# Late computation of the second gate, bias rows split before the DRAM round trip, and PSUM and ACT ordering adjustments

A Trainium2 kernel in Tile, reviewed for correctness before it was run.

## The reference

~~~python
import math
import jax, jax.numpy as jnp
from jax import lax
import numpy as np
D_MODEL = 1024
BATCH = 1
SEQ = 256
DEPTH = 1
N_HEADS_A = 8
HEAD_DIM = 64
WIDTH_A = N_HEADS_A * HEAD_DIM
IDX_HEADS = 8
IDX_DIM = 64
TOPK_MAX = 256
N_HEADS_B = 8
WIDTH_B = N_HEADS_B * HEAD_DIM
N_BUCKETS = 32
MAX_DISTANCE = 128
PEER_HEADS = 8
N_KEYS = 128
N_EXPERTS = N_KEYS * N_KEYS
PEER_QDIM = 256
PEER_HALF = PEER_QDIM // 2
PEER_TOPK = 16
Q_BLOCK = 128
TOK_CHUNK = 128
EPS = 1e-6
IN_SPLIT_SIZES = (WIDTH_A, WIDTH_A, WIDTH_A,
                  IDX_HEADS * IDX_DIM, IDX_DIM, IDX_HEADS,
                  WIDTH_B, WIDTH_B, WIDTH_B,
                  D_MODEL, D_MODEL)
IN_WIDTH = 3 * WIDTH_A + IDX_HEADS * IDX_DIM + IDX_DIM + IDX_HEADS + 3 * WIDTH_B + 2 * D_MODEL
kernel_name = "hybrid_dsa_stickbreak_peer_block"
def rmsnorm(x, g):
    xf = x.astype(jnp.float32)
    y = xf * lax.rsqrt(jnp.mean(xf * xf, axis=-1, keepdims=True) + EPS)
    return (y * g.astype(jnp.float32)).astype(x.dtype)
def modulate(h, shift, scale):
    return h * (1 + scale[:, None, :]) + shift[:, None, :]
def t5_bucket(n):
    max_exact = N_BUCKETS // 2
    nf = jnp.maximum(n, 1).astype(jnp.float32)
    large = max_exact + (jnp.log(nf / max_exact) / math.log(MAX_DISTANCE / max_exact)
                         * (N_BUCKETS - max_exact)).astype(jnp.int32)
    large = jnp.minimum(large, N_BUCKETS - 1)
    return jnp.where(n < max_exact, n, large)
def to_blocks(a, nblk):
    b = a.shape[0]
    return a.reshape(b, nblk, Q_BLOCK, *a.shape[2:]).swapaxes(0, 1)
def dsa_attention(q, k, v, qi, ki, wi, rel_bias):
    b, s, h, dh = q.shape
    topk = min(TOPK_MAX, s // 4)
    nblk = s // Q_BLOCK
    key_pos = jnp.arange(s)
    idx_scale = (IDX_DIM ** -0.5) * (IDX_HEADS ** -0.5)
    def one_block(args):
        blk, qb, qib, wib = args
        q_pos = blk * Q_BLOCK + jnp.arange(Q_BLOCK)
        rel = jax.nn.relu(jnp.einsum('bthd,bsd->bths', qib, ki))
        score = jnp.einsum('bths,bth->bts', rel, wib).astype(jnp.float32) * idx_scale
        causal = key_pos[None, :] <= q_pos[:, None]
        score = jnp.where(causal[None], score, -jnp.inf)
        top_score, idx = lax.top_k(score, topk)
        valid = jnp.isfinite(top_score)
        kg = jax.vmap(lambda kk, ii: kk[ii])(k, idx)
        vg = jax.vmap(lambda vv, ii: vv[ii])(v, idx)
        logits = jnp.einsum('bthd,btkhd->bhtk', qb, kg).astype(jnp.float32) * (dh ** -0.5)
        bias = rel_bias[t5_bucket(q_pos[None, :, None] - idx)].astype(jnp.float32)
        logits = logits + jnp.moveaxis(bias, -1, 1)
        logits = jnp.where(valid[:, None], logits, -jnp.inf)
        p = jax.nn.softmax(logits, axis=-1).astype(v.dtype)
        return jnp.einsum('bhtk,btkhd->bthd', p, vg)
    out = lax.map(one_block, (jnp.arange(nblk), to_blocks(q, nblk), to_blocks(qi, nblk), to_blocks(wi, nblk)))
    return out.swapaxes(0, 1).reshape(b, s, h * dh)
def stick_breaking_attention(q, k, v):
    b, s, h, dh = q.shape
    nblk = s // Q_BLOCK
    key_pos = jnp.arange(s)
    def one_block(args):
        blk, qb = args
        q_pos = blk * Q_BLOCK + jnp.arange(Q_BLOCK)
        z = jnp.einsum('bthd,bshd->bhts', qb, k).astype(jnp.float32) * (dh ** -0.5)
        strict = (key_pos[None, :] < q_pos[:, None])[None, None]
        log_beta = jax.nn.log_sigmoid(z)
        log_one_minus = jnp.where(strict, log_beta - z, 0.0)
        suffix = lax.cumsum(log_one_minus, axis=3, reverse=True) - log_one_minus
        a = jnp.where(strict, jnp.exp(log_beta + suffix), 0.0).astype(v.dtype)
        return jnp.einsum('bhts,bshd->bthd', a, v)
    out = lax.map(one_block, (jnp.arange(nblk), to_blocks(q, nblk)))
    return out.swapaxes(0, 1).reshape(b, s, h * dh)
def peer_ffn(h, w_q, sub_keys, u, v):
    t, d = h.shape
    qh = (h @ w_q).reshape(t, PEER_HEADS, 2, PEER_HALF)
    s = jnp.einsum('thcd,hcnd->thcn', qh, sub_keys).astype(jnp.float32)
    s1, i1 = lax.top_k(s[:, :, 0], PEER_TOPK)
    s2, i2 = lax.top_k(s[:, :, 1], PEER_TOPK)
    cand = (s1[..., :, None] + s2[..., None, :]).reshape(t, PEER_HEADS, PEER_TOPK * PEER_TOPK)
    cand_idx = (i1[..., :, None] * N_KEYS + i2[..., None, :]).reshape(t, PEER_HEADS, PEER_TOPK * PEER_TOPK)
    top_s, pos = lax.top_k(cand, PEER_TOPK)
    eidx = jnp.take_along_axis(cand_idx, pos, axis=-1)
    g = jax.nn.softmax(top_s, axis=-1)
    nchunk = t // TOK_CHUNK
    def one_chunk(args):
        hc, ec, gc = args
        pre = jnp.einsum('cd,chkd->chk', hc, u[ec]).astype(jnp.float32)
        coef = (gc * jax.nn.gelu(pre, approximate=False)).astype(h.dtype)
        return jnp.einsum('chk,chkd->cd', coef, v[ec])
    out = lax.map(one_chunk, (h.reshape(nchunk, TOK_CHUNK, d),
                              eidx.reshape(nchunk, TOK_CHUNK, PEER_HEADS, PEER_TOPK),
                              g.reshape(nchunk, TOK_CHUNK, PEER_HEADS, PEER_TOPK)))
    return out.reshape(t, d)
def setup_inputs(seed: int = 0) -> dict:
    key = jax.random.key(seed)
    ks = jax.random.split(key, 20)
    D = D_MODEL
    nrm = jax.random.normal
    x = nrm(ks[0], (BATCH, SEQ, D), jnp.float32)
    c = nrm(ks[1], (BATCH, D), jnp.float32)
    w_ada = nrm(ks[2], (DEPTH, D, 6 * D), jnp.float32) * (0.5 * D ** -0.5)
    b_ada = nrm(ks[3], (DEPTH, 6 * D), jnp.float32) * 0.01
    norm1_g = 1.0 + 0.05 * nrm(ks[4], (DEPTH, D), jnp.float32)
    norm2_g = 1.0 + 0.05 * nrm(ks[5], (DEPTH, D), jnp.float32)
    w_in = nrm(ks[6], (DEPTH, D, IN_WIDTH), jnp.float32) * D ** -0.5
    rel_bias = nrm(ks[7], (N_BUCKETS, N_HEADS_A), jnp.float32) * 0.5
    w_proj_a = nrm(ks[8], (DEPTH, WIDTH_A, D), jnp.float32) * WIDTH_A ** -0.5
    w_proj_b = nrm(ks[9], (DEPTH, WIDTH_B, D), jnp.float32) * WIDTH_B ** -0.5
    w_out = nrm(ks[10], (DEPTH, D, D), jnp.float32) * D ** -0.5
    peer_wq = nrm(ks[11], (DEPTH, D, PEER_HEADS * PEER_QDIM), jnp.float32) * D ** -0.5
    peer_sub_keys = nrm(ks[12], (DEPTH, PEER_HEADS, 2, N_KEYS, PEER_HALF), jnp.float32) * PEER_HALF ** -0.5
    peer_u = nrm(ks[13], (DEPTH, N_EXPERTS, D), jnp.float32) * D ** -0.5
    peer_v = nrm(ks[14], (DEPTH, N_EXPERTS, D), jnp.float32) * PEER_HEADS ** -0.5
    final_g = 1.0 + 0.05 * nrm(ks[15], (D,), jnp.float32)
    return {"x": x, "c": c, "w_ada": w_ada, "b_ada": b_ada, "norm1_g": norm1_g, "norm2_g": norm2_g,
            "w_in": w_in, "rel_bias": rel_bias, "w_proj_a": w_proj_a, "w_proj_b": w_proj_b,
            "w_out": w_out, "peer_wq": peer_wq, "peer_sub_keys": peer_sub_keys, "peer_u": peer_u,
            "peer_v": peer_v, "final_g": final_g}
def reference(x, c, w_ada, b_ada, norm1_g, norm2_g, w_in, rel_bias, w_proj_a, w_proj_b, w_out,
              peer_wq, peer_sub_keys, peer_u, peer_v, final_g):
    b, s, d = x.shape
    offsets = []
    acc = 0
    for size in IN_SPLIT_SIZES[:-1]:
        acc += size
        offsets.append(acc)
    cond = jax.nn.silu(c)
    for l in range(DEPTH):
        mod = (cond @ w_ada[l] + b_ada[l]).reshape(b, 6, d)
        shift1, scale1, gate1, shift2, scale2, gate2 = [mod[:, i] for i in range(6)]
        hn = modulate(rmsnorm(x, norm1_g[l]), shift1, scale1)
        proj = hn @ w_in[l]
        qa, ka, va, qi, ki, wi, qb, kb, vb, ga, gb = jnp.split(proj, offsets, axis=-1)
        hd = (b, s, -1, HEAD_DIM)
        ya = dsa_attention(qa.reshape(hd), ka.reshape(hd), va.reshape(hd),
                           qi.reshape(b, s, IDX_HEADS, IDX_DIM), ki, wi, rel_bias)
        yb = stick_breaking_attention(qb.reshape(hd), kb.reshape(hd), vb.reshape(hd))
        merged = jax.nn.sigmoid(ga) * (ya @ w_proj_a[l]) + jax.nn.sigmoid(gb) * (yb @ w_proj_b[l])
        x = x + gate1[:, None, :] * (merged @ w_out[l])
        hn2 = modulate(rmsnorm(x, norm2_g[l]), shift2, scale2)
        f = peer_ffn(hn2.reshape(b * s, d), peer_wq[l], peer_sub_keys[l], peer_u[l], peer_v[l]).reshape(b, s, d)
        x = x + gate2[:, None, :] * f
    return rmsnorm(x, final_g)
_drawn_inputs = setup_inputs
def setup_inputs(seed=0):
    import zlib
    import numpy as np
    out = dict(_drawn_inputs(seed))
    spreads = {}
    factors = {'b_ada': 5.488, 'norm1_g': 4.382, 'norm2_g': 4.082, 'rel_bias': 3.143}
    for name, (base, spread) in spreads.items():
        noise = np.random.default_rng([zlib.crc32(name.encode()), seed]).standard_normal(out[name].shape)
        drawn = base * np.exp(spread * noise) if base else spread * noise
        out[name] = __import__('jax').numpy.asarray(drawn.astype(out[name].dtype))
    for name, factor in factors.items():
        out[name] = (out[name] * factor).astype(out[name].dtype)
    return out
~~~

## The kernel before

This version passed the check below.

Parts that the change does not touch are left out, as marked.

~~~python
import math
from contextlib import ExitStack, nullcontext
import numpy as np
import concourse.bass as bass
import concourse.tile as tile
from concourse import mybir
F32 = mybir.dt.float32
F32R = mybir.dt.float32r
F16 = mybir.dt.float16
BF = mybir.dt.bfloat16
U32 = mybir.dt.uint32
AF = mybir.ActivationFunctionType
OP = mybir.AluOpType
AX = mybir.AxisListType
PSUM = bass.MemoryType.PSUM
DRAM = bass.MemoryType.DRAM
P = 128
T = 256
D = 1024
ND = 8
EPS = 1e-6
NEG = -3.0e38
GONE = -3.3e38
MASK = -1.0e30
GS = 16384.0
N_BUCKETS = 32
IDX_SCALE = (64 ** -0.5) * (8 ** -0.5)
RAW_AHEAD = 3
SPLIT_AHEAD = 2
VEC0 = 8
TB = 8
VC = 1
KL = 3
VEC_AHEAD = 2
VQ = lambda nc: nc.sync
S0 = 48
BUD = {"topk": 2600, "gates": 2680}
LO = 1180
BQ = 2500
class Halves:
# ... lines 41 to 44 left out
class Stream:
    def __init__(self, tc, pools, items):
        self.tc, self.nc, self.items = tc, tc.nc, items
        self.raw, self.hi, self.lo = pools
        self.raws, self.parts = {}, {}
        self.mark, self.marka = [], []
        self.vec, self.out = None, {"mat": 0, "vec": 0}
        self.il = self.isp = self.ic = 0
        self.share, self.by_dve = True, 0
        self.behind = {}
    def load(self):
        kind, src, _ = self.items[self.il]
        if kind == "vec":
            t = self.vec.tile([P, D], F32, tag="vraw", name="vraw")
            VQ(self.nc).dma_start(t, src)
        else:
            t = self.raw.tile([P, D], F32, tag="raw", name="raw")[:, :src.shape[-1]]
# ... lines 62 to 65 left out
    def split(self):
# ... lines 67 to 76 left out
        else:
            n = raw.shape[-1]
            h = self.hi.tile([P, D], F32R, tag="h", name="wh")[:, :n]
            self.marka.append(nc.scalar.activation(h, raw, AF.Copy).ins)
            l = self.lo.tile([P, D], F32R, tag="l", name="wl")[:, :n]
# ... lines 82 to 89 left out
        self.isp += 1
    def next(self):
        while self.items[self.ic][0] == "vec":
            if self.isp <= self.ic:
# ... lines 94 to 102 left out
def body(tc, A, out, dbg=None):
# ... lines 104 to 106 left out
    pool = lambda name, bufs, stack=enter, **k: stack(tc.tile_pool(name=name, bufs=bufs, reuse_waits="tile", **k))
    def tap(name, t):
        if dbg is not None and name in dbg:
            nc.sync.dma_start(dbg[name], t)
    cst = pool("cst", 1)
    ring = (pool("raw", RAW_AHEAD + 1), pool("hi", SPLIT_AHEAD + 1), pool("lo", SPLIT_AHEAD + 1))
    keep = pool("keep", 1)
    scr = enter(tc.tile_pool(name="scr", bufs=1, space=DRAM))
    mod = cst.tile([P, 48], F32, name="mod")
    par = cst.tile([P, 64], F32, name="par")
    def vec(j, after=None):
        def f(raw):
            vins[j] = nc.vector.tensor_tensor_reduce(raw, raw, cond, 1.0, par[:, j:j + 1], OP.mult, OP.add,
                                                     accum_out=mod[:, j:j + 1]).ins
            if after and rstd:
                after()
        return ("vec", A["ada"][j], f)
    V = nc.vector
    rstd, vins, hins, xins, yins = [], {}, [], [], []
    items = []
    for dt in range(ND):
        items += [vec(dt), vec(8 + dt, (lambda d: lambda: make_hn(d))(dt))]
        items += [("mat", A["w1"][dt, h], V) for h in range(2)]
    late = [vec(j) for j in range(16, 48)]
    k = 0
    for nm, n in (("w2", 29), ("wpa", 4), ("wpb", 4), ("wout", 8), ("wq", 16)):
        for i in range(n):
            items.append(("mat", A[nm][i], None if nm == "wq" and i > 2 else V))
            k += 1
            while late and (32 - len(late)) * (45 - VEC0) < 32 * (k - VEC0):
                items.append(late.pop(0))
    assert not late
    for kind in "uv":
        for i in range(P):
            items.append(("mat", A[kind][i], V if kind == "v" else None))
    S = Stream(tc, ring, items)
    ident = cst.tile([P, P], F32, name="ident")
    ones = cst.tile([P, P], F32, name="ones")
    nc.vector.memset(ones, 1.0)
    nc.gpsimd.affine_select(ident, ones, pattern=[[-1, P]], base=0, channel_multiplier=1,
                            compare_op=OP.is_equal, fill=0.0)
    epsc = cst.tile([P, 1], F32, name="epsc")
    nc.vector.memset(epsc, EPS)
    identb = cst.tile([P, P], BF, name="identb")
    nc.gpsimd.tensor_copy(identb, ident)
    zb = cst.tile([P, P], BF, name="zb")
    nc.vector.memset(zb, 0.0)
    dmask = cst.tile([P, P], BF, name="dmask")
    nc.gpsimd.affine_select(dmask, zb, pattern=[[1, P]], base=0, channel_multiplier=-1,
                            compare_op=OP.is_gt, fill=MASK)
    iota = cst.tile([P, P], F32, name="iota")
    nc.gpsimd.iota(iota, pattern=[[1, P]], base=0, channel_multiplier=0, allow_small_or_imprecise_dtypes=True)
    hh = keep.tile([P, ND, T], F32R, name="hh")
    hl = keep.tile([P, ND, T], F32R, name="hl")
    x2s = ExitStack()
    x2 = pool("x2p", 1, x2s.enter_context).tile([P, ND, T], F32, name="x2")
    mixs = ExitStack()
    mix = pool("mix", 1, mixs.enter_context)
    mw = pool("mw", 2, mixs.enter_context)
    S.vec = pool("vraw", VEC_AHEAD + 1, mixs.enter_context)
    cond = mix.tile([P, D], F32, name="cond")
    low = mix.tile([P, P], F32, tag="ki2", name="low")
    nc.gpsimd.affine_select(low, ones, pattern=[[-1, P]], base=0, channel_multiplier=1,
                            compare_op=OP.is_gt, fill=0.0)
    flip32 = mix.tile([P, P], F32, tag="wiT", name="flip32")
    nc.gpsimd.affine_select(flip32, ones, pattern=[[1, P]], base=1 - P, channel_multiplier=1,
                            compare_op=OP.is_equal, fill=0.0)
    flip = mix.tile([P, P], F32R, name="flip")
    nc.gpsimd.tensor_copy(flip, flip32)
    lowr = mix.tile([P, P], F32R, name="lowr")
    nc.gpsimd.tensor_copy(lowr, low)
    onesr = mix.tile([P, P], F32R, name="onesr")
    nc.gpsimd.tensor_copy(onesr, ones)
    tc.keep_in_program_order(nc.scalar.preload_act_table(AF.Sigmoid))
    crow = mix.tile([1, D], F32, tag="q4", name="crow")
    nc.sync.dma_start(crow, A["c"])
    for i in range(0, ND, 2):
        nc.sync.dma_start(x2[:, i:i + 2], A["xT"][:, i:i + 2])
    relb = mix.tile([N_BUCKETS, 8], F32, name="relb")
    oneh = mw.tile([N_BUCKETS, 384], F32, tag="ex", name="oneh")
# ... lines 187 to 190 left out
    def rstd_of(ps, table, after=None, first=None):
        n = ps.shape[-1]
        v, s = [mw.tile([P, T], F32, tag=t, name=t)[:, :n] for t in ("b4a", "b4b")]
        r = mix.tile([P, T], F32, tag="ki2", name="rr")[:, :n]
        with tc.issue_after(table):
            nc.scalar.activation(r, ps, AF.Ln, bias=epsc, scale=1.0 / D)
        with tc.issue_after(after) if after else nullcontext():
            nc.vector.tensor_scalar(v, ps, 1.0 / D, EPS, op0=OP.mult, op1=OP.add)
        xins.append(nc.scalar.activation(r, r, AF.Exp, scale=-0.5).ins)
        if first is not None:
            S.mark.append(nc.gpsimd.tensor_mul(first, first, r).ins)
        nc.vector.tensor_mul(s, r, r)
        nc.vector.scalar_tensor_tensor(s, s, -0.5, v, op0=OP.mult, op1=OP.mult)
        if first is not None:
            nc.vector.scalar_tensor_tensor(first, s, 1.5, first, op0=OP.add, op1=OP.mult)
        nc.vector.scalar_tensor_tensor(r, s, 1.5, r, op0=OP.add, op1=OP.mult)
        return r
    def norm(dt, ts, r, g, shift):
        y = xr[:, dt, ts]
        if r is not None:
            yins.append(nc.vector.scalar_tensor_tensor(y, x2[:, dt, ts], g, r, op0=OP.mult, op1=OP.mult).ins)
        hins.append(nc.scalar.activation(hh[:, dt, ts], y, AF.Identity, bias=shift).ins)
        nc.vector.scalar_tensor_tensor(hl[:, dt, ts], y, shift, hh[:, dt, ts].bitcast(F32), op0=OP.add,
                                       op1=OP.subtract)
    def three(ps, wh, wl, xh, xl, start, stop, **k):
        nc.tensor.matmul(ps, wh, xh, start=start, stop=False, **k)
        nc.tensor.matmul(ps, wh, xl, start=False, stop=False, **k)
        nc.tensor.matmul(ps, wl, xh, start=False, stop=stop, **k)
    xr = mix.tile([P, ND, T], F32, tag="b8", name="xr")
    g1 = cst.tile([P, 16], F32, name="g1")
    bias = mix.tile([P, 8, T], F32, tag="d8", name="bias")
    brow = scr.tile([8, 384], F32, name="brow")
    def make_hn(dt):
        g, shift = g1[:, dt:dt + 1], mod[:, dt:dt + 1]
        gain = par[:, 48 + dt:49 + dt]
        nc.scalar.activation(g, mod[:, 8 + dt:9 + dt], AF.Identity, scale=gain, bias=gain)
        if dt == 0:
            norm(dt, slice(0, T), rstd[0], g, shift)
            return
        y = mw.tile([P, T], F32, tag="b4b", name="y")
        nc.scalar.activation(hh[:, dt], xr[:, dt], AF.Identity, scale=g, bias=shift)
        nc.scalar.activation(y, xr[:, dt], AF.Identity, scale=g, bias=shift)
        S.behind[4 * dt + 3] = nc.vector.tensor_sub(hl[:, dt], y, hh[:, dt].bitcast(F32)).ins
    p0s = ExitStack()
    p0 = pool("p0", 1, p0s.enter_context, space=PSUM)
    sq = mix.tile([P, ND, T], F32, tag="a8", name="sq")
    cb = [p0.tile([P, 512], F32, name=f"cb{i}") for i in range(2)]
    ss = p0.tile([P, 512], F32, name="ss")
    rb = p0.tile([P, 512], F32, name="rb")
    done = [None]
    def on_pe(*a, **k):
        with tc.issue_after(done[0]) if done[0] else nullcontext():
            done[0] = nc.tensor.matmul(*a, **k).ins
    for i in range(2):
        on_pe(cb[i], ones[:1], crow[:, i * 512:(i + 1) * 512], start=True, stop=True)
    on_act = None
    def act(*a, **k):
        nonlocal on_act
        with tc.issue_after(on_act) if on_act else nullcontext():
            on_act = nc.scalar.activation(*a, **k).ins
    hs = [slice(0, 512), slice(512, 1024)]
    for i in range(2):
        for k in (4 * i, 4 * i + 2):
            act(sq[:, k:k + 2], x2[:, k:k + 2], AF.Square)
        act(cond[:, hs[i]], cb[i], AF.Sigmoid)
    table = preload()
    nc.gpsimd.tensor_add(sq[:, :2], sq[:, :2], sq[:, 2:4])
    on_dve = None
    def dve(f, *a):
        nonlocal on_dve
        with tc.issue_after(on_dve) if on_dve else nullcontext():
            on_dve = f(*a).ins
    dve(nc.vector.tensor_mul, cond[:, hs[0]], cond[:, hs[0]], cb[0])
    dve(nc.vector.tensor_add, sq[:, 4:6], sq[:, 4:6], sq[:, 6:8])
    dve(nc.vector.tensor_add, sq[:, :2], sq[:, :2], sq[:, 4:6])
    dve(nc.vector.tensor_add, sq[:, 0], sq[:, 0], sq[:, 1])
    dve(nc.vector.tensor_mul, cond[:, hs[1]], cond[:, hs[1]], cb[1])
    on_pe(ss[:, :T], ones, sq[:, 0], start=True, stop=True)
    on_pe(rb[:8, :384], relb, oneh, start=True, stop=True)
    for _ in range(2):
        S.split()
    rstd.append(rstd_of(ss[:, :T], table, vins[0]))
    make_hn(0)
    with tc.issue_after(xins[-1]), tc.issue_after(yins[-1]):
        S.split()
        nc.vector.tensor_tensor(xr[:, 1:], x2[:, 1:], rstd[0][:, None, :].to_broadcast([P, ND - 1, T]), op=OP.mult)
        for _ in range(2):
            S.split()
    rbs = mw.tile([8, 384], F32, tag="ex", name="rbs")
    with tc.issue_after(hins[-1]):
        nc.scalar.activation(rbs, rb[:8, :384], AF.Copy)
    nc.gpsimd.dma_start(brow, rbs)
    p0s.close()
    p1s = ExitStack()
    p1 = pool("p1", 1, p1s.enter_context, space=PSUM)
    acc = [p1.tile([P, 512], F32, name=f"a{i}") for i in range(8)]
    for dt in range(ND):
        for half in range(2):
            wh, wl = S.next()
            for jj in range(8):
                j = half * 8 + jj
                three(acc[j // 2][:, (j % 2) * T:(j % 2 + 1) * T], wh[:, jj * P:(jj + 1) * P],
                      wl[:, jj * P:(jj + 1) * P], hh[:, dt], hl[:, dt], dt == 0 and j % 2 == 0, dt == ND - 1,
                      skip_group_check=True)
    qi = mix.tile([P, 4, T], F32, tag="q4", name="qi")
    qa = mix.tile([P, 4, T], F32, name="qa")
    ka = mix.tile([P, 4, T], F32, name="ka")
    qb = mix.tile([P, 4, T], F32, name="qb")
    kb = mix.tile([P, 4, T], F32, name="kb")
    ki2 = mix.tile([P, T], F32, name="ki2")
    wiT = mix.tile([P, T], F32, name="wiT")
# ... lines 302 to 304 left out
    nc.scalar.activation(wiT[64:], acc[2][64:, :T], AF.Copy)
    nc.sync.dma_start(ki2[64:], ki2[:64])
    nc.scalar.activation(qa[:, 0], acc[2][:, T:], AF.Copy, scale=0.125)
    nc.vector.tensor_copy(c3(qi, 2), acc[1])
# ... lines 309 to 316 left out
    yh = [mix.tile([P, 4, T], F32R, name="yh0"), None]
    yl = [mix.tile([P, 4, T], F32R, name="yl0"), None]
    psm = pool("psm", 2, space=PSUM)
    pats = ExitStack()
    pat = pool("pat", 6, pats.enter_context, space=PSUM)
    at = lambda: pat.tile([P, 512], F32, tag="at", name="at")
    va = mix.tile([P, 2, 512], F32, name="va")
    vb = mix.tile([P, 2, 512], F32, name="vb")
    gate = [mix.tile([P, 8, T], F32, tag="b8", name="gateA"), mix.tile([P, 8, T], F32, tag="c8", name="gateB")]
    madd = [mix.tile([P, T], BF, name=f"madd{i}") for i in range(2)]
    def attention():
        brev = mix.tile([P, 8, T], F32, tag="c8", name="brev")
        nc.sync.dma_start(brev, bass.AP(tensor=brow[:].tensor, offset=brow[:].offset,
                                        ap=[[1, P], [384, 8], [1, T]]))
        wi = mix.tile([P, 2, 8], F32, name="wi")
        w = at()
        for tt in range(2):
            nc.tensor.transpose(w[:, tt * 64:tt * 64 + 64], wiT[64:, tt * P:(tt + 1) * P], ident[64:, 64:])
        nc.vector.tensor_copy(wi, w[:, :P].rearrange("p (a b) -> p a b", a=2)[:, :, :8])
        yield
        rels = {}
        for tt in (1, 0):
            n = (tt + 1) * P
            rel = mix.tile([P, 8, n], F32, tag="a8" if tt else "r4", name=f"rel{tt}")
            rels[tt] = rel
            per = 512 // n
            for h0 in range(0, 8, 2 * per):
                for e in range(2):
                    s = at()
                    r = slice(64 * e, 64 * e + 64)
                    for k in range(per):
                        nc.tensor.matmul(s[:, k * n:(k + 1) * n], qi[r, h0 // 2 + k, tt * P:(tt + 1) * P], ki2[r, :n],
                                         start=True, stop=True)
                    nc.scalar.activation(rel[:, h0 + e:h0 + 2 * per:2], s.rearrange("p (a b) -> p a b", a=per),
                                         AF.Relu)
                yield
        for tt in (1, 0):
            n = (tt + 1) * P
            rel = rels[tt]
            sc = mw.tile([P, T], F32, tag="b4a", name="isc")[:, :n]
            nc.vector.tensor_scalar(sc, rel[:, 0], wi[:, tt, 0:1], 0.0, op0=OP.mult, op1=OP.add)
            for h in range(1, 8):
                nc.vector.scalar_tensor_tensor(sc, rel[:, h], wi[:, tt, h:h + 1], sc, op0=OP.mult, op1=OP.add)
            nc.vector.tensor_scalar(sc, sc, IDX_SCALE, None, op0=OP.mult)
            sm = mw.tile([P, T], F32, tag="b4b", name="ism")[:, :n]
            nc.gpsimd.affine_select(sm, sc, pattern=[[-1, n]], base=tt * P, channel_multiplier=1,
                                    compare_op=OP.is_ge, fill=NEG)
            yield
            m8 = mw.tile([P, 8], F32, name="m8")
# ... lines 366 to 369 left out
                    yield
            mk = mw.tile([P, T], BF, name="mk")[:, :n]
            nc.vector.tensor_scalar(mk, sm, GONE, MASK, op0=OP.not_equal, op1=OP.mult)
            nc.gpsimd.affine_select(madd[tt][:, :n], mk, pattern=[[-1, n]], base=tt * P, channel_multiplier=1,
                                    compare_op=OP.is_ge, fill=MASK)
            yield
            if tt == VC:
                b2 = mix.tile([P, 8, T], F32R, tag="b8", name="b2")
                bparts = ((yh[0], yl[0]), (b2[:, :4], b2[:, 4:]))
                for i, (bh, bl) in enumerate(bparts):
                    b = brev[:, 4 * i:4 * i + 4]
                    with tc.issue_after(S.marka[-1]):
                        nc.scalar.activation(bh, b, AF.Copy)
                        nc.gpsimd.tensor_sub(bl, b, bh.bitcast(F32))
        tap("madd", madd[1])
        for h in range(0, 8, 2):
            fl = at()
            for k, part in enumerate(bparts[h // 4]):
                nc.tensor.matmul(fl, flip, c3(part, h % 4), start=k == 0, stop=k == 1)
            nc.scalar.activation(bias[:, h:h + 2].rearrange("p a b -> p (a b)"), fl, AF.Copy)
        units = [(tt, q) for tt in (1, 0) for q in range(2)]
        L, Pm = {}, {}
        def a1(i):
            tt, q = units[i]
            n, off = (tt + 1) * P, (1 - tt) * P
            lt = [at(), at()]
            heads = [(r, e) for r in range(2) for e in range(2)]
            for r, e in heads:
                rr, hp = slice(64 * r, 64 * r + 64), 2 * q + e
                on_pe(lt[r][:, e * T:e * T + n], qa[rr, hp, tt * P:(tt + 1) * P], ka[rr, hp, :n],
                      start=e == 0, stop=False, skip_group_check=True)
            for r, e in heads:
                on_pe(lt[r][:, e * T:e * T + n], identb, madd[tt][:, :n], start=False, stop=True,
                      skip_group_check=True)
            lg = mw.tile([P, 4, T], F32, tag="b4a", name="lg")
            st = mw.tile([P, 16], F32, name="st")
            for k in range(4):
                e, r = divmod(k, 2)
                nc.vector.tensor_tensor_reduce(lg[:, k, :n], lt[r][:, e * T:e * T + n], bias[:, 4 * q + k, off:off + n],
                                               1.0, NEG, OP.add, OP.max, accum_out=st[:, k:k + 1])
            nc.vector.tensor_scalar(st[:, 4:8], st[:, 0:4], -1.0, None, op0=OP.mult)
            for k in range(4):
                nc.scalar.activation(lg[:, k, :n], lg[:, k, :n], AF.Exp, bias=st[:, 4 + k:5 + k],
# ... lines 413 to 417 left out
        def a2(i):
# ... lines 419 to 421 left out
            pt = mw.tile([P, 8, P], F32, tag="b4b", name="pt")
# ... lines 423 to 446 left out
        Z, E = {}, {}
        yh[1] = mix.tile([P, 4, T], F32R, tag="q4", name="yh1")
        yl[1] = mix.tile([P, 4, T], F32R, tag="r4", name="yl1")
        def b1(hp):
            lb = mw.tile([P, 2, 384], F32, tag="b4a", name="lb")
            ex = mw.tile([P, 2, 384], F32, name="ex")
            lm = mw.tile([P, 2, 384], F32, tag="ex", name="lm")
# ... lines 454 to 467 left out
            lh = mw.tile([P, 2, 384], F32R, tag="b4b", name="lh")
            nc.scalar.activation(lh, lm, AF.Copy)
            ll = mix.tile([P, 2, 384], F32R, name="ll")
            nc.vector.tensor_sub(ll, lm, lh.bitcast(F32))
            Z[hp] = (lb, (lh, ll))
        def b2(hp):
            lb, parts = Z.pop(hp)
            s0, s1 = at(), at()
# ... lines 476 to 532 left out
    mm = lambda: psm.tile([P, 512], F32, tag="mm", name="mm")
# ... lines 534 to 558 left out
    m1 = mix.tile([P, ND, T], F32, tag="a8", name="m1")
    ml = [mix.tile([P, 4, T], F32R, tag=t, name=f"ml{t}") for t in ("qa", "ka")]
# ... lines 561 to 569 left out
    tap("yA", yh[0].bitcast(F32))
    tap("yB", yh[1].bitcast(F32))
    mh = mix.tile([P, ND, T], F32R, tag="d8", name="mh")
    for i in range(4):
        wh, wl = S.next()
        o = mm()
        for jj in range(2):
            col_piece(wh, wl, 4, yh[1], yl[1], o[:, jj * T:(jj + 1) * T], jj)
        m = mw.tile([P, 512], F32, tag="ex", name="m")
        for a, b in ((0, 1), (1, 2)) if i == 3 else ((0, 2),):
# ... lines 580 to 584 left out
            nc.vector.tensor_sub(f(ml[i // 2], 2 * i % 4), m[:, c], f(mh, 2 * i).bitcast(F32))
    nc.vector.scalar_tensor_tensor(g1[:, 8:], mod[:, 32:40], 1.0, par[:, 56:64], op0=OP.add, op1=OP.mult)
    mlk = Halves(ml)
    table = preload()
    ss = at()
    sq = mix.tile([P, ND, T], F32, tag="c8", name="sq2")
    xr = mix.tile([P, ND, T], F32, tag="b8", name="xr2")
    def residual(i, o):
        nc.vector.scalar_tensor_tensor(x2[:, i], o[:, :T], mod[:, 16 + i:17 + i], x2[:, i], op0=OP.mult, op1=OP.add)
        nc.scalar.activation(sq[:, i], x2[:, i], AF.Square)
        if 0 < i < ND - 1:
            nc.gpsimd.tensor_add(sq[:, 0], sq[:, 0], sq[:, i])
    two = [(S.next(), mm()) for _ in range(2)]
    for ks in (range(6), range(6, ND)):
        for (wh, wl), o in two:
            for k in ks:
                three(o[:, :T], wh[:, k * P:(k + 1) * P], wl[:, k * P:(k + 1) * P], mh[:, k], mlk[:, k], k == 0,
                      k == ND - 1)
    for i, (_, o) in enumerate(two):
        residual(i, o)
    for i in range(2, ND):
        wh, wl = S.next()
        o = mm()
        col_piece(wh, wl, ND, mh, mlk, o[:, :T], 0)
        residual(i, o)
    xscr = scr.tile([2, P, D], F32, name="xscr")
    gscr = scr.tile([8, P], F32, name="gscr")
    xts = mix.tile([P, 4, 512], F32, tag="a8", name="xts")
    def ordered(*a, **k):
        with tc.issue_after(done[0]):
            done[0] = nc.tensor.transpose(*a, **k).ins
    def turned(q, tt, d0, behind=None):
        tp = at()
        for e in range(4):
            ordered(tp[:, e * P:(e + 1) * P], x2[:, d0 + e, tt * P:(tt + 1) * P], ident)
        with tc.issue_after(behind) if behind else nullcontext():
            nc.scalar.activation(xts[:, q], tp, AF.Copy)
    turned(0, 0, 0)
    turned(1, 1, 0)
    for j in (0, ND - 1):
        on_pe(ss[:, :T], ones, sq[:, j], start=j == 0, stop=j > 0)
    nc.gpsimd.tensor_scalar(xr[:, 0], x2[:, 0], g1[:, 8:9], 0.0, op0=OP.mult, op1=OP.add)
    r = rstd_of(ss[:, :T], table, first=xr[:, 0])
    exp = xins[-1]
    for dt in range(ND):
        norm(dt, slice(0, T), r if dt else None, g1[:, 8 + dt:9 + dt], mod[:, 24 + dt:25 + dt])
    tap("x2", x2)
    tp = at()
    ordered(tp[:8, :P], mod[:, 40:48], ident)
    gr = mw.tile([8, P], F32, tag="ex", name="gr")
    with tc.issue_after(exp):
        nc.scalar.activation(gr, tp[:8, :P], AF.Copy)
    turned(2, 0, 4, exp)
    turned(3, 1, 4, exp)
    with tc.issue_after(S.mark[-1]):
        nc.gpsimd.dma_start(gscr, gr)
        for q, (tt, d0) in enumerate(((0, 0), (1, 0), (0, 512), (1, 512))):
            nc.gpsimd.dma_start(xscr[tt, :, d0:d0 + 512], xts[:, q])
    pats.close()
    mixs.close()
    x2s.close()
    scs = ExitStack()
    sps = pool("sps", 4, scs.enter_context, space=PSUM)
    main = pool("main", 1)
    Xlo = main.tile([P, S0, T], F32, name="Xlo")
    iota2 = main.tile([P, P, 2], F16, name="iota2")
    i1T = main.tile([P, T], F16, name="i1T")
    i2T = main.tile([P, T], F16, name="i2T")
    gh = main.tile([P, T], F16, name="gh")
    gl = main.tile([P, T], F16, name="gl")
    tks = ExitStack()
    tk = pool("tk", 1, tks.enter_context)
    tw = pool("tw", 2, tks.enter_context)
    ix = [[tk.tile([P, P], F32, name=f"ix{tt}{k}") for k in range(3)] for tt in range(2)]
    sk = [tk.tile([P, D], F32, name=f"sk{i}") for i in range(2)]
    for i in range(2):
        nc.gpsimd.dma_start(sk[i], A["sk"][i])
    V1 = [tk.tile([P, 8, 16], F32, name=f"V1{i}") for i in range(2)]
    V2 = [tk.tile([P, 8, 16], F32, name=f"V2{i}") for i in range(2)]
    I1 = [tk.tile([P, 8, 16], U32, name=f"I1{i}") for i in range(2)]
    I2 = [tk.tile([P, 8, 16], U32, name=f"I2{i}") for i in range(2)]
    TV = [tk.tile([P, 8, 16], F32, name=f"TV{i}") for i in range(2)]
    TP = [tk.tile([P, 8, 16], U32, name=f"TP{i}") for i in range(2)]
    scores = {}
    def top16(src, n, v, ix):
        tmp = tw.tile([P, P], F32, name="tmp")[:, :n]
# ... lines 671 to 675 left out
    NC = 88
    row0 = tk.tile([P, 16, P], BF, name="row0")
    col = tk.tile([P, 16, P], BF, name="col")
    r1 = tk.tile([P, 16], F32, name="r1")
    r2 = tk.tile([P, 16], F32, name="r2")
# ... lines 681 to 684 left out
    def lookup(sel, table, op, vals, o):
        eq = tk.tile([P, 16, P], BF, name="eq")
# ... lines 687 to 700 left out
    def turn(tt):
        tp = sps.tile([P, 512], F32, tag="s", name="tp")
# ... lines 703 to 707 left out
        gt = tk.tile([P, P], F32, name=f"gt{tt}")
# ... lines 709 to 711 left out
    def topk():
        cands = []
        for h in range(8):
# ... lines 715 to 722 left out
            if h % 4 == 3:
                hs = slice(h - 3, h + 1)
                for tt in range(2):
                    cand = tk.tile([P, 4, NC], F32, name=f"cand{h}{tt}")
# ... lines 727 to 740 left out
        nc.scalar.activation(col, iota[:, :16, None].to_broadcast([P, 16, P]), AF.Copy)
        nc.scalar.activation(iota2, iota[:, :, None].to_broadcast([P, P, 2]), AF.Copy)
        es = []
        for tt in range(2):
            e = tw.tile([P, 8, 16], F32, name="e")
            nc.vector.tensor_tensor(e, TV[tt], TV[tt][:, :, 0:1].to_broadcast([P, 8, 16]), op=OP.subtract)
            es.append(e)
        for tt in range(2):
# ... lines 749 to 751 left out
            c = tw.tile([P, P], F32, name="c")
            nc.vector.tensor_copy(by(c), kh(TP[tt]))
            cb = tw.tile([P, P], BF, name="cb")
            nc.vector.tensor_copy(cb, c)
            dv = tw.tile([P, 16, 8], BF, name="dv")
            i1 = tw.tile([P, 8, 16], F32, name="i1")
# ... lines 758 to 761 left out
            yield 1500
            yield from lookup(cb, row0, OP.is_ge, dv, ix[tt][0])
            if tt:
                turn(0)
            else:
                for a in es:
                    nc.scalar.activation(a, a, AF.Exp)
            m = [tw.tile([P, 8, 16], U32, name=f"m{n}") for n in (7, 3)]
            f = [tw.tile([P, P], F32, name=f"f{n}") for n in (7, 3)]
            for q, n in enumerate((7, 3)):
                nc.vector.tensor_scalar(m[q], TP[tt], n, None, op0=OP.bitwise_and)
                nc.vector.tensor_copy(by(f[q]), kh(m[q]))
            yield 900
            nc.vector.tensor_sub(f[1], f[1], f[0])
            nc.vector.scalar_tensor_tensor(f[1], c, 40.0, f[1], op0=OP.is_ge, op1=OP.mult)
            nc.vector.tensor_add(f[1], f[1], f[0])
            nc.vector.tensor_sub(f[1], f[1], c)
            nc.vector.scalar_tensor_tensor(f[1], c, 16.0, f[1], op0=OP.is_ge, op1=OP.mult)
            nc.vector.tensor_add(cb, f[1], c)
            l2 = tw.tile([P, 16, 8], BF, name="l2")
# ... lines 782 to 784 left out
            sm = tw.tile([P, 8], F32, name="sm")
            nc.vector.tensor_reduce(sm, e, op=OP.add, axis=AX.X)
            nc.vector.reciprocal(sm, sm)
            nc.vector.tensor_tensor(by(ix[tt][2]), kh(e), sm[:, None, :].to_broadcast([P, 16, 8]), op=OP.mult)
            yield 600
        yield 3000
        turn(1)
        yield 400
    X, late = [(Xlo, 0, S0)], {}
    state = {"left": 0.0, "done": 0, "gated": 0}
    def slot(i):
        t, a, _ = X[i >= S0]
        return t[:, i - a]
    def gates():
        prev = None
        for t0 in range(0, T + TB, TB):
            cur = None
            if t0 < T:
# ... lines 803 to 806 left out
                o1, oh, ol = [late["oneb"].tile(shape, F16, name=f"o{k}") for k in range(3)]
# ... lines 808 to 814 left out
            if prev:
                o1, o2, tb = prev
                gp = late["gps"].tile([P, TB, P], F32, tag="g", name="gp")
# ... lines 818 to 850 left out
    def score(h):
        sp = sps.tile([P, 512], F32, tag="s", name="sp")
        for tt in range(2):
            for c in range(2):
                nc.tensor.matmul(sp[:, (tt * 2 + c) * P:(tt * 2 + c + 1) * P], qs[c][:, tt * P:(tt + 1) * P],
                                 sk[h // 4][:, ((h % 4) * 2 + c) * P:((h % 4) * 2 + c + 1) * P], start=True, stop=True)
        s = tk.tile([P, 4, P], F32, name=f"s{h}")
        nc.scalar.activation(s.rearrange("p a b -> p (a b)"), sp, AF.Copy)
        scores[h] = s
    for j in range(16):
        n = S.by_dve
        wh, wl = S.next()
        o = sps.tile([P, 512], F32, tag="s", name="oj") if 0 < j < 3 else mm()
        col_piece(wh, wl, ND, hh, hl, o[:, :T], 0)
        if j % 2 == 0 and j > 0:
            score(j // 2 - 1)
        q = tw.tile([P, T], F32, tag=f"q{j % 2}", name=f"q{j % 2}")
# ... lines 868 to 871 left out
    def u_tile(i):
        wh, wl = S.next()
        o = mm()
        col_piece(wh, wl, ND, hh, hl, o[:, :T], 0)
        t0, x = state["gated"], slot(i)
        if t0 < T:
            nc.scalar.activation(x[:, t0:], o[:, t0:T], AF.Gelu)
        if t0:
            g = late["gel"].tile([P, T], F32, name="g")
            nc.scalar.activation(g[:, :t0], o[:, :t0], AF.Gelu)
            nc.vector.tensor_mul(x[:, :t0], g[:, :t0], x[:, :t0])
        state["done"] = i + 1
    gst, stage = ExitStack(), "topk"
    def to_gates():
        tks.close()
        scs.close()
        X.append((pool("X", 1).tile([P, P - S0, T], F32, name="Xhi"), S0, P - S0))
        late["gel"] = pool("gel", 2)
        late["oneb"] = pool("oneb", 2, gst.enter_context)
        late["gps"] = pool("gps", 2, gst.enter_context, space=PSUM)
    def coef(i):
        c = slot(i)
        ch = late["work"].tile([P, T], F32R, name="ch")
        nc.scalar.activation(ch, c, AF.Copy)
        cl = late["work"].tile([P, T], F32R, name="cl")
        nc.vector.tensor_sub(cl, c, ch.bitcast(F32))
        return ch, cl
    def to_second():
        gst.close()
        late["work"] = pool("work", 3)
    for i in range(P):
        if stage == "topk" and i == S0:
            while run(bg, 3000):
                pass
            bg, stage = None, "between"
        if stage == "between":
            to_gates()
            bg, stage = gates(), "gates"
        if i == P - 1:
            if bg is not None:
                while run(bg, 3000):
                    pass
                to_second()
# ... lines 915 to 917 left out
        if i == P - 1:
            tc.keep_in_program_order(nc.scalar.preload_act_table(AF.Sqrt))
        if bg is not None and not run(bg, BUD[stage] - LO * (S.by_dve - n)):
            if stage == "topk":
                bg, stage = None, "between"
            else:
                bg, stage = None, "second"
                to_second()
    acp = pool("acp", 1, space=PSUM)
    accs = [acp.tile([P, 512], F32, name=f"acc{q}") for q in range(4)]
    def v_part(i, cc, wt, q):
        (ch, cl), (wh, wl) = cc, wt
        ts, half = slice(q // 2 * P, q // 2 * P + P), slice(q % 2 * 512, q % 2 * 512 + 512)
        for k, (a, b) in enumerate(((ch, wh), (ch, wl), (cl, wh))):
            nc.tensor.matmul(accs[q], a[:, ts], b[:, half], start=i == 0 and k == 0, stop=i == 127 and k == 2,
                             skip_group_check=True)
    def v_tile(i, cc, wt):
        (ch, cl), (wh, wl) = cc, wt
        for tt in range(2):
            ts = slice(tt * P, (tt + 1) * P)
            for k, (a, b) in enumerate(((ch, wh), (ch, wl), (cl, wh))):
                for half in range(2):
                    nc.tensor.matmul(accs[tt * 2 + half], a[:, ts], b[:, half * 512:(half + 1) * 512],
                                     start=i == 0 and k == 0, stop=i == 127 and k == 2, skip_group_check=True)
    held = []
    for i in range(P):
        cc = nextc
        if i + 1 < P:
            nextc = coef(i + 1)
        if i < P - KL:
            v_tile(i, cc, S.next())
        else:
            held.append((i, cc, S.next()))
    wide = lambda a, n: Xlo[:, a:a + n].rearrange("p a b -> p (a b)")
    xt, g2, fg = [wide(0, 4), wide(4, 4)], wide(8, 4), wide(12, 4)
    nc.sync.dma_start(g2, gscr.rearrange("a b -> (a b)")[None, :].to_broadcast([P, D]))
    for tt in range(2):
        nc.sync.dma_start(xt[tt], xscr[tt])
    nc.sync.dma_start(fg, A["fg"].to_broadcast([P, D]))
    st = late["work"].tile([P, 2, 8], F32, name="fst")
    for tt in range(2):
        y = [wide(16 + 4 * tt + 2 * i, 2) for i in range(2)]
        for i in range(2):
            for args in held:
                v_part(*args, tt * 2 + i)
            nc.vector.tensor_mul(y[i], accs[tt * 2 + i], g2[:, hs[i]])
            nc.vector.tensor_add(y[i], y[i], xt[tt][:, hs[i]])
            nc.scalar.activation(wide(24 + 4 * tt + 2 * i, 2), y[i], AF.Square, accum_out=st[:, tt, i:i + 1])
            eng = nc.vector if tt and i else nc.gpsimd
            eng.tensor_mul(xt[tt][:, hs[i]], y[i], fg[:, hs[i]])
        a = st[:, tt]
# ... lines 969 to 987 left out
def pack(i):
    C = np.ascontiguousarray
    f = {k: np.asarray(v) for k, v in i.items()}
    A = {}
# ... lines 992 to 1017 left out
def kernel(**inputs):
# ... lines 1019 to 1022 left out
    for name, a in pack(inputs).items():
        arrays[f"in_{name}"] = a
        aps[name] = nc.dram_tensor(f"in_{name}", a.shape, mybir.dt.from_np(a.dtype), kind="ExternalInput").ap()
    o = nc.dram_tensor("out_0_dram", (T, D), F32, kind="ExternalOutput").ap()
# ... lines 1027 to 1031 left out
~~~

## The change

The last eight conditioning columns (gate2) leave the early vector stream and are computed during the second expert pass, from a copy of `cond` saved in DRAM and reloaded. The relative-bias rows are split into high and low F32R parts while still `[8, 384]`, so the expanded windows arrive by DMA already split and the large copies and subtractions in attention go away. The first two output-projection tiles use the attention PSUM pool, and the two softmax exponentials are queued behind the latest Gelu. The aim is less DMA and vector work in the crowded first part, with unchanged arithmetic.

~~~diff
--- before.py
+++ after.py
@@ -26,12 +26,13 @@
 N_BUCKETS = 32
 IDX_SCALE = (64 ** -0.5) * (8 ** -0.5)
 RAW_AHEAD = 3
 SPLIT_AHEAD = 2
-VEC0 = 8
+VEC0, VEC1, NL = 8, 37, 24
 TB = 8
 VC = 1
 KL = 3
+GATE0 = 8
 VEC_AHEAD = 2
 VQ = lambda nc: nc.sync
 S0 = 48
 BUD = {"topk": 2600, "gates": 2680}
@@ -126,15 +127,15 @@
     items = []
     for dt in range(ND):
         items += [vec(dt), vec(8 + dt, (lambda d: lambda: make_hn(d))(dt))]
         items += [("mat", A["w1"][dt, h], V) for h in range(2)]
-    late = [vec(j) for j in range(16, 48)]
+    late = [vec(j) for j in range(16, 40)]
     k = 0
     for nm, n in (("w2", 29), ("wpa", 4), ("wpb", 4), ("wout", 8), ("wq", 16)):
         for i in range(n):
             items.append(("mat", A[nm][i], None if nm == "wq" and i > 2 else V))
             k += 1
-            while late and (32 - len(late)) * (45 - VEC0) < 32 * (k - VEC0):
+            while late and (NL - len(late)) * (VEC1 - VEC0) < NL * (k - VEC0):
                 items.append(late.pop(0))
     assert not late
     for kind in "uv":
         for i in range(P):
@@ -154,9 +155,9 @@
     dmask = cst.tile([P, P], BF, name="dmask")
     nc.gpsimd.affine_select(dmask, zb, pattern=[[1, P]], base=0, channel_multiplier=-1,
                             compare_op=OP.is_gt, fill=MASK)
     iota = cst.tile([P, P], F32, name="iota")
-    nc.gpsimd.iota(iota, pattern=[[1, P]], base=0, channel_multiplier=0, allow_small_or_imprecise_dtypes=True)
+    iotas = nc.gpsimd.iota(iota, pattern=[[1, P]], base=0, channel_multiplier=0, allow_small_or_imprecise_dtypes=True).ins
     hh = keep.tile([P, ND, T], F32R, name="hh")
     hl = keep.tile([P, ND, T], F32R, name="hl")
     x2s = ExitStack()
     x2 = pool("x2p", 1, x2s.enter_context).tile([P, ND, T], F32, name="x2")
@@ -218,9 +219,9 @@
         nc.tensor.matmul(ps, wl, xh, start=False, stop=stop, **k)
     xr = mix.tile([P, ND, T], F32, tag="b8", name="xr")
     g1 = cst.tile([P, 16], F32, name="g1")
     bias = mix.tile([P, 8, T], F32, tag="d8", name="bias")
-    brow = scr.tile([8, 384], F32, name="brow")
+    brow = [scr.tile([8, 384], F32R, name=f"brow{i}") for i in range(2)]
     def make_hn(dt):
         g, shift = g1[:, dt:dt + 1], mod[:, dt:dt + 1]
         gain = par[:, 48 + dt:49 + dt]
         nc.scalar.activation(g, mod[:, 8 + dt:9 + dt], AF.Identity, scale=gain, bias=gain)
@@ -268,8 +269,11 @@
     on_pe(ss[:, :T], ones, sq[:, 0], start=True, stop=True)
     on_pe(rb[:8, :384], relb, oneh, start=True, stop=True)
     for _ in range(2):
         S.split()
+    cscr = scr.tile([1, D], F32, name="cscr")
+    with tc.issue_after(iotas):
+        nc.gpsimd.dma_start(cscr, cond[:1])
     rstd.append(rstd_of(ss[:, :T], table, vins[0]))
     make_hn(0)
     with tc.issue_after(xins[-1]), tc.issue_after(yins[-1]):
         S.split()
@@ -278,9 +282,14 @@
             S.split()
     rbs = mw.tile([8, 384], F32, tag="ex", name="rbs")
     with tc.issue_after(hins[-1]):
         nc.scalar.activation(rbs, rb[:8, :384], AF.Copy)
-    nc.gpsimd.dma_start(brow, rbs)
+    rbh, rbl = [mw.tile([8, 384], F32R, tag=f"rb{i}", name=f"rb{i}") for i in range(2)]
+    with tc.issue_after(hins[-1]):
+        nc.scalar.activation(rbh, rbs, AF.Copy)
+    nc.gpsimd.tensor_sub(rbl, rbs, rbh.bitcast(F32))
+    for part, row in zip((rbh, rbl), brow):
+        nc.gpsimd.dma_start(row, part)
     p0s.close()
     p1s = ExitStack()
     p1 = pool("p1", 1, p1s.enter_context, space=PSUM)
     acc = [p1.tile([P, 512], F32, name=f"a{i}") for i in range(8)]
@@ -324,11 +333,14 @@
     vb = mix.tile([P, 2, 512], F32, name="vb")
     gate = [mix.tile([P, 8, T], F32, tag="b8", name="gateA"), mix.tile([P, 8, T], F32, tag="c8", name="gateB")]
     madd = [mix.tile([P, T], BF, name=f"madd{i}") for i in range(2)]
     def attention():
-        brev = mix.tile([P, 8, T], F32, tag="c8", name="brev")
-        nc.sync.dma_start(brev, bass.AP(tensor=brow[:].tensor, offset=brow[:].offset,
-                                        ap=[[1, P], [384, 8], [1, T]]))
+        b2 = mix.tile([P, 8, T], F32R, tag="b8", name="b2")
+        bparts = ((yh[0], yl[0]), (b2[:, :4], b2[:, 4:]))
+        for i in range(2):
+            for part, row in zip(bparts[i], brow):
+                nc.gpsimd.dma_start(part, bass.AP(tensor=row[:].tensor, offset=row[:].offset + 4 * i * 384,
+                                                  ap=[[1, P], [384, 4], [1, T]]))
         wi = mix.tile([P, 2, 8], F32, name="wi")
         w = at()
         for tt in range(2):
             nc.tensor.transpose(w[:, tt * 64:tt * 64 + 64], wiT[64:, tt * P:(tt + 1) * P], ident[64:, 64:])
@@ -372,16 +384,8 @@
             nc.vector.tensor_scalar(mk, sm, GONE, MASK, op0=OP.not_equal, op1=OP.mult)
             nc.gpsimd.affine_select(madd[tt][:, :n], mk, pattern=[[-1, n]], base=tt * P, channel_multiplier=1,
                                     compare_op=OP.is_ge, fill=MASK)
             yield
-            if tt == VC:
-                b2 = mix.tile([P, 8, T], F32R, tag="b8", name="b2")
-                bparts = ((yh[0], yl[0]), (b2[:, :4], b2[:, 4:]))
-                for i, (bh, bl) in enumerate(bparts):
-                    b = brev[:, 4 * i:4 * i + 4]
-                    with tc.issue_after(S.marka[-1]):
-                        nc.scalar.activation(bh, b, AF.Copy)
-                        nc.gpsimd.tensor_sub(bl, b, bh.bitcast(F32))
         tap("madd", madd[1])
         for h in range(0, 8, 2):
             fl = at()
             for k, part in enumerate(bparts[h // 4]):
@@ -593,9 +597,9 @@
         nc.vector.scalar_tensor_tensor(x2[:, i], o[:, :T], mod[:, 16 + i:17 + i], x2[:, i], op0=OP.mult, op1=OP.add)
         nc.scalar.activation(sq[:, i], x2[:, i], AF.Square)
         if 0 < i < ND - 1:
             nc.gpsimd.tensor_add(sq[:, 0], sq[:, 0], sq[:, i])
-    two = [(S.next(), mm()) for _ in range(2)]
+    two = [(S.next(), at()) for _ in range(2)]
     for ks in (range(6), range(6, ND)):
         for (wh, wl), o in two:
             for k in ks:
                 three(o[:, :T], wh[:, k * P:(k + 1) * P], wl[:, k * P:(k + 1) * P], mh[:, k], mlk[:, k], k == 0,
@@ -628,17 +632,11 @@
     exp = xins[-1]
     for dt in range(ND):
         norm(dt, slice(0, T), r if dt else None, g1[:, 8 + dt:9 + dt], mod[:, 24 + dt:25 + dt])
     tap("x2", x2)
-    tp = at()
-    ordered(tp[:8, :P], mod[:, 40:48], ident)
-    gr = mw.tile([8, P], F32, tag="ex", name="gr")
-    with tc.issue_after(exp):
-        nc.scalar.activation(gr, tp[:8, :P], AF.Copy)
     turned(2, 0, 4, exp)
     turned(3, 1, 4, exp)
     with tc.issue_after(S.mark[-1]):
-        nc.gpsimd.dma_start(gscr, gr)
         for q, (tt, d0) in enumerate(((0, 0), (1, 0), (0, 512), (1, 512))):
             nc.gpsimd.dma_start(xscr[tt, :, d0:d0 + 512], xts[:, q])
     pats.close()
     mixs.close()
@@ -764,9 +762,10 @@
             if tt:
                 turn(0)
             else:
                 for a in es:
-                    nc.scalar.activation(a, a, AF.Exp)
+                    with tc.issue_after(state["gelu"]):
+                        state["gelu"] = nc.scalar.activation(a, a, AF.Exp).ins
             m = [tw.tile([P, 8, 16], U32, name=f"m{n}") for n in (7, 3)]
             f = [tw.tile([P, P], F32, name=f"f{n}") for n in (7, 3)]
             for q, n in enumerate((7, 3)):
                 nc.vector.tensor_scalar(m[q], TP[tt], n, None, op0=OP.bitwise_and)
@@ -874,9 +873,9 @@
         o = mm()
         col_piece(wh, wl, ND, hh, hl, o[:, :T], 0)
         t0, x = state["gated"], slot(i)
         if t0 < T:
-            nc.scalar.activation(x[:, t0:], o[:, t0:T], AF.Gelu)
+            state["gelu"] = nc.scalar.activation(x[:, t0:], o[:, t0:T], AF.Gelu).ins
         if t0:
             g = late["gel"].tile([P, T], F32, name="g")
             nc.scalar.activation(g[:, :t0], o[:, :t0], AF.Gelu)
             nc.vector.tensor_mul(x[:, :t0], g[:, :t0], x[:, :t0])
@@ -898,8 +897,11 @@
         return ch, cl
     def to_second():
         gst.close()
         late["work"] = pool("work", 3)
+        late["row"] = pool("row", 1)
+        late["cond"] = late["row"].tile([P, D], F32, name="cond2")
+        nc.sync.dma_start(late["cond"], cscr.to_broadcast([P, D]))
     for i in range(P):
         if stage == "topk" and i == S0:
             while run(bg, 3000):
                 pass
@@ -938,10 +940,23 @@
             for k, (a, b) in enumerate(((ch, wh), (ch, wl), (cl, wh))):
                 for half in range(2):
                     nc.tensor.matmul(accs[tt * 2 + half], a[:, ts], b[:, half * 512:(half + 1) * 512],
                                      start=i == 0 and k == 0, stop=i == 127 and k == 2, skip_group_check=True)
-    held = []
+    held, row = [], None
     for i in range(P):
+        j, step = divmod(i - GATE0, 10)
+        if 0 <= j < ND and step == 0:
+            row = late["row"].tile([P, D], F32, name="row")
+            nc.sync.dma_start(row, A["ada"][40 + j])
+        if 0 <= j < ND and step == 5:
+            nc.vector.tensor_tensor_reduce(row, row, late["cond"], 1.0, par[:, 40 + j:41 + j], OP.mult, OP.add,
+                                           accum_out=mod[:, 40 + j:41 + j])
+        if i == GATE0 + 10 * ND:
+            tp = mm()
+            nc.tensor.transpose(tp[:8, :P], mod[:, 40:48], ident)
+            gr = late["work"].tile([8, P], F32, name="gr")
+            nc.scalar.activation(gr, tp[:8, :P], AF.Copy)
+            nc.gpsimd.dma_start(gscr, gr)
         cc = nextc
         if i + 1 < P:
             nextc = coef(i + 1)
         if i < P - KL:
~~~

## The check

The check is the build for the chip, then a run in the instruction-level simulator with its race detector on. The run must end, and the outputs must be finite and agree with the reference within bounds. The ways it can end:

A. it passes
B. a data race: two accesses to the same memory (SBUF, PSUM or DRAM) that nothing orders, a PSUM bank conflict among them
C. a semaphore race: a wait that different increments can meet, or an increment or clear that is not ordered with a wait and can change what the wait sees
D. deadlock or hang: instructions wait on each other for ever, whether the build finds the cycle, the simulator stops, or the run times out
E. NaN or inf turns up in an output or on the way
F. wrong values: finite, but they differ from the reference by more than the check allows
G. a read of memory that was never written or still holds another tile's data, or an access out of bounds
H. the build refuses the kernel: no space, an operand or instruction that the hardware rules do not allow, or a check of the builder such as low-precision accumulation
I. the chip stops the program with an error

## The review, before the run

**SBUF space in the second pass (least trusted).** `to_second` now adds pool `row`, and `work` gains `gr`. Bytes per partition, from the visible tiles:
- `cst` about 2,848, the ring 40,960 and `keep` 16,384.
- `main` 51,712, `Xhi` 81,920 and `gel` 2,048. The running sum is 195,872.
- `work` with three buffers: `ch` and `cl` 6,144, `gr` 1,536, `fst` 192.
- `row` and `cond2`: 8,192.

The total is 211,936. The SBUF page of the Trainium skill gives 224 KiB less 16 KiB of descriptor scratch, which is 212,992. It fits by about 1 KiB, provided the omitted tail adds no large `work` tile. The visible tail keeps its big operands in `Xlo` through `wide`.

**SBUF space in the mixing phase.** `rb0` and `rb1` in `mw` cost 2 × 2 × 1,536 = 6,144. The visible tiles sum to about 196,000 with them, leaving roughly 16 KB for omitted tiles.

**F32R through DRAM.** `brow` is now two F32R tiles. The DMA page of the Trainium skill says a float32r destination always counts as a cast and needs the GpSimd queue. Both `nc.gpsimd.dma_start(row, part)` and the window loads use that queue. The values are already rounded, so a second rounding changes nothing. The high and low parts equal the old ones element by element.

**Window indices.** The largest offset for `i = 1` is 1536 + 127 + 3·384 + 255 = 3070, below 3072. The destinations `yh[0]`, `yl[0]` and the halves of `b2` match how `bparts[h // 4]` is read. The later `def b2` rebinds the name only after the slices are taken.

**Slot order on `b8` and `c8`.** `xr` has its last reads in `make_hn(7)`, inside the w1 stream. `b2` is written when attention starts and `gateA` later, so the order stays `xr`, `b2`, `gateA`. Removing `brev` only loosens `c8`.

**Vector stream.** With 24 items over k = 8..37, `vec(39)` is appended at k = 36, after `wpb` tile 2. `S.next()` for `wpb` tile 3 must pass it, so `mod[:, 32:40]` is written before `g1[:, 8:]` reads it. `assert not late` holds.

**gate2.** `cond` is complete before the `cscr` DMA is traced, and the DRAM tile orders the later reload. `divmod(i - GATE0, 10)` gives loads at i = 8, 18, …, 78 and reductions at 13, …, 83. The transpose at i = 88 follows all eight. For i < 8, j is −1 and excluded. `row` has one slot, and each load follows the previous reduction in program order, so no cycle forms. The `par` and `mod` columns match the old `vec(j)`. `gscr` is written well before the final `g2` load.

**PSUM.** In the second pass `psm` takes two banks and `acp` four. `tp = mm()` therefore lies outside the open accumulators, and only `tp[:8, :P]` is written and read. In the output projection, `two`, the four `turned` tiles and `ss` make seven tiles over six `at` slots. The first `o` is released by `residual` before the seventh tile is needed.

**Exp behind Gelu.** `state["gelu"]` must exist before the exponentials are traced. They follow all eight heads, and the shown loop scores only heads 0 to 6. Head 7 can be scored only after it, and the first `u_tile` has `gated` = 0, so it sets the key. The exact place where the generator is driven is omitted, but heads, candidates and the first lookup exceed one budget. The edge points only to earlier ACT work.

**DRAM ordering.** `brow` is now written and read on one queue. Both ends are tracked tiles, so a completion wait is expected rather than reliance on queue order.

**Cold spots.** `cond2` waits on the sync queue for `oneb` memory, which only earlier-traced work holds. Reads of `mod[:, 40:48]` before the late pass are gone from the visible code.

A 0.71, B 0.04, C 0.01, D 0.06, E 0.01, F 0.04, G 0.02, H 0.10, I 0.01

Forecast: A

## The result

The version passed the check. It also gave the right result on a Trainium2 chip.

## An earlier try

An earlier version of this change read memory that it had not written, or went out of bounds:

~~~text
RuntimeError: Attempt to read data for sbuf tensor mod_72 (id: 6) accessed memory that's partially uninitialized
~~~

From that version to this one:

~~~diff
--- before.py
+++ after.py
@@ -21,19 +21,19 @@
 EPS = 1e-6
 NEG = -3.0e38
 GONE = -3.3e38
 MASK = -1.0e30
 GS = 16384.0
 N_BUCKETS = 32
 IDX_SCALE = (64 ** -0.5) * (8 ** -0.5)
 RAW_AHEAD = 3
 SPLIT_AHEAD = 2
-VEC0, VEC1, NL = 8, 41, 24
+VEC0, VEC1, NL = 8, 37, 24
 TB = 8
 VC = 1
 KL = 3
 GATE0 = 8
 VEC_AHEAD = 2
 VQ = lambda nc: nc.sync
 S0 = 48
 BUD = {"topk": 2600, "gates": 2680}
 LO = 1180
~~~

## Why

**The stream schedule decides it.** The earlier try differed only in `VEC0, VEC1, NL = 8, 41, 24` and stopped on a read of `mod_72` that was "partially uninitialized". The reader that fits is `nc.vector.scalar_tensor_tensor(g1[:, 8:], mod[:, 32:40], ...)`, traced after the four-trip loop over `wpb`. A write traced after a read cannot order that read. The columns must therefore be produced by trace order.

Mat tiles count as k = 1..29 for `w2`, 30..33 for `wpa`, 34..37 for `wpb` and 38..45 for `wout`. With e vectors already emitted, the loop appends another while `(NL - len(late)) * (VEC1 - VEC0) < NL * (k - VEC0)`.

- **VEC1 = 41.** The test is 33e < 24(k − 8). For `vec(37)` (e = 21) it first holds at k = 37. For `vec(38)` it holds at k = 39, and for `vec(39)` at k = 40. All three come after the last `wpb` tile. Look-ahead in `Stream` may have covered some of them, but evidently not all.
- **VEC1 = 37.** The test is 29e < 24(k − 8). For `vec(39)` (e = 23), 667 < 672 holds at k = 36. It sits before the `wpb` tile with k = 37, and `while self.items[self.ic][0] == "vec":` makes that tile's `S.next()` pass it. All of `mod[:, 32:40]` is written first, without relying on look-ahead.

By this count 37 is the largest value with that property. At 38, `vec(39)` moves to k = 37, after the last `wpb` tile, and the result would hang on look-ahead lines that are left out. That value was not run. The old schedule, 32 vectors with an end of 45, put `vec(39)` at k = 35.

**The moved columns.** Loads come at i = 8, 18, …, 78 and reductions at 13, …, 83. `if i == GATE0 + 10 * ND:` is i = 88, so the transpose of `mod[:, 40:48]` follows all eight. `gscr` is stored there and read only after the loop. A `GATE0` of 48 or more would put the transpose outside `range(P)`, leaving `gscr` unwritten; not run. The single `row` slot is safe because each load is traced after the previous reduction, which Tile makes it wait for.

**`cond` through DRAM.** The store to `cscr` is traced after both halves of `cond` are finished and before `mixs.close()`. The reload in `to_second` is ordered through the tracked DRAM tile.

**Bias halves.** Both the row stores and the window loads use `nc.gpsimd.dma_start`, the queue that may cast to float32r. The last element read is 1536 + 127 + 3·384 + 255 = 3070, inside 3072. The split is per element, so splitting before the window expansion gives the same halves. Moving these DMAs to `nc.sync` should be refused at build; not run.

**PSUM.** `psm` holds two banks and `acp` four, so `tp = mm()` does not touch the open accumulators. In the output projection, `ss`, `two` and the four `turned` tiles make seven `at` tiles over six slots; the seventh can reuse a slot that `residual` has already read.

**Not settled.** The pass shows only that the SBUF total fits. The earlier message names `mod`, not the instruction, so the `g1` line is inferred from the counts. The constants `RAW_AHEAD`, `SPLIT_AHEAD` and `VEC_AHEAD` are printed, but the lines of `Stream` that apply them are left out.

## On a chip

The DRAM rows of `brow` must have landed before the window loads on the same GpSimd queue read them. The check's race detector covers DRAM, but nothing printed shows whether it counts two DMAs on one queue as ordered; the DMA page of the Trainium skill says that sharing a queue does not order two DMAs and that only the completion semaphore does. Here this version also gave the right result on a Trainium2 chip, which is one observation and not a proof for every timing.

## The review in hindsight

The forecast was right, and the step that decided it is the one the earlier try tests: "`vec(39)` is appended at k = 36, after `wpb` tile 2. `S.next()` for `wpb` tile 3 must pass it". That ties the producer to the reader of `mod[:, 32:40]` by count, and the same count with 41 in place of 37 shows the failure.

The low G of 0.02 was right for the printed value, but the review did not state the margin. By the count alone the schedule had no slack: one more in `VEC1` moves `vec(39)` past the last `wpb` tile. Solving the inequality for the largest safe `VEC1` would have shown this from the printed code. The review's remark that `assert not late` holds is true but adds nothing to the order, which it had shown separately: the assertion checks that every vector is emitted, not that it is emitted before its reader, and it would pass at 41 as well.

## What to carry to other kernels

When work is spread over a stream by a pacing formula, compute the position of the last item each reader needs and compare it with where that reader is traced; an assertion that the list was emptied does not show this. Changing the number of items or the end point calls for redoing the count, because the items keep their order but not their positions. Under Tile a producer traced after its reader is not a missing wait: the read finds whatever the bytes held before, and the simulator refused it here because some had never been written.
